# A change to a kernel

A Trainium2 kernel in raw Bass. Each change is traced through the code before it is run; then its result is given, and at the end why.

## The inputs

From the reference program:

~~~python
D_MODEL = 1024
BATCH = 1
SEQ = 512
DEPTH = 1
CTX_LEN = 256
GRID_W = 64
N_HEADS = 8
HEAD_DIM = 64
D_ATT = N_HEADS * HEAD_DIM
WIN_ROWS_MAX = 8
WIN_COLS = 16
D_CONV = 512
CONV_WIDTH = 31
N_GROUPS = 4
EXPERTS_PER_GROUP = 8
N_EXPERTS = N_GROUPS * EXPERTS_PER_GROUP
TOP_K_IN_GROUP = 2
D_EXPERT = 512
MOE_BLOCK = 128
NORM_EPS = 1e-6
NEG_INF = -1e30
Q0 = 0
K0 = Q0 + D_ATT
V0 = K0 + D_ATT
GLU0 = V0 + D_ATT
GA0 = GLU0 + 2 * D_CONV
GB0 = GA0 + D_MODEL
D_IN = GB0 + D_MODEL
MIX_WIDTH = D_MODEL
POOL_WIDTH = MIX_WIDTH // 2
POOL_WINDOWS = (2, 4, 8, 16)
N_POOL_GROUPS = len(POOL_WINDOWS)
POOL_GROUP_WIDTH = POOL_WIDTH // N_POOL_GROUPS
ATTN_WIDTH = MIX_WIDTH - POOL_WIDTH
N_HEADS_2 = ATTN_WIDTH // HEAD_DIM
IN_WIDTH = POOL_WIDTH + 3 * ATTN_WIDTH + N_HEADS_2
D_FF = 4 * D_MODEL
BLOCK_Q = 128
LN_EPS = 1e-5
NEG_INF_2 = -1e30
ALPHA = float((2.0 * DEPTH) ** 0.25)
BETA = float((8.0 * DEPTH) ** -0.25)
_drawn_inputs = setup_inputs
def setup_inputs(seed=0):
    out = dict(first_inputs(seed))
    for name, value in second_inputs(seed + 1).items():
        if name != "x":
            out[name + "_2"] = value
    return out
def setup_inputs(seed=0):
    import zlib
    import numpy as np
    out = dict(_drawn_inputs(seed))
    spreads = {}
    factors = {'ctx': 2.951,
     'b_mod': 4.598,
     'norm_mix': 8.0,
     'rpb': 8.0,
     'conv_b': 8.0,
     'conv_ln_g': 8.0,
     'conv_ln_b': 8.0,
     'norm_ffn': 3.773,
     'b_router_group': 8.0,
     'b_router_expert': 8.0,
     'final_norm': 2.734,
     'b_f_2': 64.0,
     'pool_scale_2': 3.064,
     'ln2_b_2': 2.667}
    for name, (base, spread) in spreads.items():
        noise = np.random.default_rng([zlib.crc32(name.encode()), seed]).standard_normal(out[name].shape)
        drawn = base * np.exp(spread * noise) if base else spread * noise
        out[name] = __import__('jax').numpy.asarray(drawn.astype(out[name].dtype))
    for name, factor in factors.items():
        out[name] = (out[name] * factor).astype(out[name].dtype)
    return out
~~~

## The kernel

This version passes the check below. Parts that the changes do not touch are left out, as marked.

~~~python
from contextlib import ExitStack
import concourse.bass as bass
from concourse import mybir
F32 = mybir.dt.float32
F32R = mybir.dt.float32r
I32 = mybir.dt.int32
U32 = mybir.dt.uint32
ALU = mybir.AluOpType
ACT = mybir.ActivationFunctionType
AX = mybir.AxisListType
P = 128
D = 1024
SEQ = 512
CTX = 256
KC = D // P
# ... lines 16 to 20 left out
LN_EPS = 1e-5
# ... lines 22 to 38 left out
def mixer_stage(nc, cst, x_mid, mod_col, cols, flex, g_hi, g_lo, vals, kq, spare, stream, split, halves, route, w,
                dram, sems, kept_sems, expert_landed):
    used = []
    with ExitStack() as ctx:
        def sb(name, shape, dt=F32):
            return ctx.enter_context(nc.sbuf_tensor("mixer_" + name, shape, dt))
        def sem(name):
            used.append(sems.enter_context(nc.semaphore("mixer_" + name)))
            return used[-1]
        def kept_sem(name):
            return kept_sems.enter_context(nc.semaphore("mixer_" + name))
        bank = [ctx.enter_context(nc.psum_tensor(f"mixer_bank{i}", [P, 512], F32)) for i in range(8)]
        ident, ones = cst["ident"], cst["ones"]
# ... lines 52 to 58 left out
        c_wide = sb("c_wide", [P, D])
# ... lines 60 to 72 left out
        V_BMOD, V_NORM, V_CB, V_CG, V_CO = 0, 48, 56, 60, 64
        early = [vals[:, 2048:4096], flex[:, 2048:4096], flex[:, 0:2048], kq[:, 0:2048],
# ... lines 75 to 94 left out
        mean_t, rstd = flex[:, 4096:4608], flex[:, 4608:5120]
# ... lines 96 to 100 left out
        offset = table[:, 2724:2760]
# ... lines 102 to 125 left out
        def reads_upto(engine, t):
            return sum(1 for (s, _) in TILES[:t + 1] if READER[names[s]] == engine)
# ... lines 128 to 145 left out
        BY_DVE = (4, 5, 6, 3, 7)
# ... lines 147 to 196 left out
        scaled = sem("scaled")
        athi_done = sem("athi_done")
        atlo_done = sem("atlo_done")
        mean_ready = sem("mean_ready")
        cent_ready = sem("cent_ready")
        csq_ready = sem("csq_ready")
        ysum_ready = sem("ysum_ready")
# ... lines 204 to 210 stand in the diff
        cvlo_done = sem("cvlo_done")
        ga_done = sem("ga_done")
        gb_done = sem("gb_done")
        m_done = sem("m_done")
# ... lines 215 to 226 left out
        rstd_ready = sem("rstd_ready")
# ... lines 228 to 258 left out
        def _(sp):
            sp.dma_start(cols[:], w["cols"]).then_inc(cols_landed, 16)
            sp.dma_start(c_wide[:], w["c_wide"][:, 0:D]).then_inc(c_landed[0], 16)
            def early_unit(u):
                if u in BY_PE:
                    sp.dma_start(as_k8(early[u]), w_mod[:, :, 256 * u:256 * u + 256]).then_inc(early_landed[u], 16)
                else:
                    sp.dma_start(early[u].rearrange("p (f k) -> p f k", f=2), w_mod_t[u])\
# ... lines 267 to 294 left out
            sp.dma_start(cctx_wide, w["c_wide"][:, D:2 * D]).then_inc(c_landed[1], 16)
# ... lines 296 to 302 left out
            for r, (kind, idx) in enumerate(RING):
                if r < 2:
                    continue
# ... lines 306 to 310 left out
                if kind == "mod":
                    sp.dma_start(raw[r % 2].rearrange("p (f k) -> p f k", f=2), w_mod_t[idx])\
                      .then_inc(raw_landed[r % 2], 16)
                    continue
# ... lines 315 to 328 left out
        def _(pool):
            n = [0]
            def step(ins):
                n[0] += 1
                ins.then_inc(pool_step, 1)
                pool.wait_ge(pool_step, n[0])
            pool.memset(ones[:], 1.0).then_inc(ident_ready, 1)
# ... lines 336 to 345 left out
            pool.wait_ge(early_done, 4 * len(BY_DVE))
# ... lines 347 to 364 left out
        def _(act):
# ... lines 366 to 370 left out
            for c in range(KC):
                act.wait_ge(xt_landed[c // 4], 16)
                act.activation(sq_lat[:, c, :], x_mid[:, c, :], ACT.Square).then_inc(xsq_ready, 1)
# ... lines 374 to 380 left out
            act.activation(rs_col[:], rs_col[:], ACT.Sqrt).then_inc(xstd_ready, 1)
            def h_pair(p):
                act.wait_ge(s1_ready, p + 1)
                for c in (2 * p, 2 * p + 1):
# ... lines 385 to 387 left out
                    act.activation(tmp[c % 2], x_mid[:, c, :], ACT.Identity, scale=s1[:, c:c + 1],
# ... lines 389 to 402 left out
            def read_tile(t):
# ... lines 404 to 414 left out
                else:
                    dst, view = kqv_tile(s, k, t)
                    ins = act.activation(dst, view, ACT.Copy, scale=HD ** -0.5 if name == "q" else 1.0)
                ins.then_inc(read_act, 1)
            for s in range(10):
# ... lines 420 to 426 left out
                if s == 1:
                    act.wait_ge(ct_landed, 16)
                    for c in range(KC):
                        act.activation(sq_ctx[:, c, :], ctx_t[:, c, :], ACT.Square).then_inc(xsq_ready, 1)
                if s == 2:
                    act.wait_ge(xvar_ready, 2)
                    act.activation(rs_ctx, rs_ctx, ACT.Sqrt).then_inc(xstd_ready, 1)
                    for c in range(KC, 2 * KC):
                        ctx_high(c)
            def probabilities(n):
                act.wait_ge(m_ready, n + 1)
                for e in range(2):
                    at = 2 * n + e
                    act.activation(s_t[n % 2][e], s_t[n % 2][e], ACT.Exp, bias=m_neg[:, at:at + 1],
                                   accum_out=r_sum[:, at:at + 1]).then_inc(p_ready, 1)
            def normalised(n):
                act.wait_ge(rinv_ready, n + 1)
                for e in range(2):
                    at = 2 * n + e
                    act.activation(s_t[n % 2][e], s_t[n % 2][e], ACT.Identity, scale=r_inv[:, at:at + 1])\
                       .then_inc(scaled, 1)
# ... lines 448 to 462 left out
            def conv_silu():
                act.wait_ge(cn_ready, 4)
                for c in range(4):
                    act.activation(y_conv[:, c, :], y_conv[:, c, :], ACT.Silu,
                                   scale=cols[:, V_CG + c:V_CG + c + 1], bias=cols[:, V_CO + c:V_CO + c + 1])\
# ... lines 468 to 473 left out
            for n in range(N_IT + 2):
# ... lines 475 to 481 left out
                    att_high(ATT_SPLIT[n])
                if n == 8:
                    for c in range(4):
                        act.wait_ge(cent_ready, c + 1)
# ... lines 486 to 492 stand in the diff
                    read_tile(GATE0 + t)
                    if t % 2:
                        high(12 + t // 2)
                if n == N_IT:
# ... lines 497 to 506 left out
            def residual(c):
                act.wait_ge(read_dve, reads_upto("dve", first_tile[22] + c))
                if c < KC - 1:
                    act.activation(xs[:, c, :], x_mid[:, c, :], ACT.Identity, scale=s2[:, c:c + 1]).then_inc(xs_done, 1)
                if c >= 3:
                    act.wait_ge(rsum_done, c - 2)
                act.activation(sq_new[c % 2] if c else sq_sum, x_mid[:, c, :], ACT.Square).then_inc(rsq_done, 1)
# ... lines 514 to 526 left out
            act.activation(r_std, r_std, ACT.Sqrt).then_inc(rstd_ready, 1)
        @block.vector
        def _(dve):
            n_step = [0]
            def step(ins):
                n_step[0] += 1
                ins.then_inc(dve_step, 1)
                dve.wait_ge(dve_step, n_step[0])
            sums = [0]
            def unit_sum(u, f, which):
# ... lines 537 to 541 left out
                dve.tensor_tensor_reduce(junk[k % 2], early[u][:, 1024 * f:1024 * f + 1024],
                                         (c_wide[:], cctx_wide)[which], 1.0, 0.0, ALU.mult, ALU.add,
                                         early_sum[:, 2 * u + f, which:which + 1]).then_inc(early_done, 1)
            def low(s):
                r = ring_pos["split", s]
                dve.wait_ge(hi_done, s + 1)
                dve.tensor_tensor(w_lo[s % 2][:], raw[r % 2], w_hi[s % 2][:].bitcast(F32), ALU.subtract)\
# ... lines 549 to 551 left out
            def pair_columns(p):
                dve.wait_ge(early_done, sums[0])
                if p in BY_PE:
                    dve.wait_ge(pe_mod_done, BY_PE.index(p) + 1)
# ... lines 556 to 568 left out
            def h_low(c):
                dve.wait_ge(hhi_done, c + 1)
                dve.tensor_tensor(h_lo[:, c, :], tmp[c % 2], h_hi[:, c, :].bitcast(F32), ALU.subtract)\
# ... lines 572 to 585 left out
            dve.tensor_scalar(rs_col[:], bank[5][:, 0:TC], 1.0 / D, NORM_EPS, ALU.mult, ALU.add).then_inc(xvar_ready, 1)
            unit_sum(4, 1, 0)
            dve.wait_ge(xstd_ready, 1)
            step(dve.reciprocal(rs_col[:], rs_col[:]))
# ... lines 590 to 628 left out
            def ctx_low(c):
                dve.wait_ge(hhi_done, c + 1)
                dve.scalar_tensor_tensor(out=gc_lo[:, c - KC, :], in0=tmp[c % 2][:, 0:CTX],
                                         scalar=mod_ctx[:, c - KC:c - KC + 1], in1=gc_hi[:, c - KC, :].bitcast(F32),
                                         op0=ALU.add, op1=ALU.subtract).then_inc(hlo_done, 1)
            def ctx_columns():
                dve.wait_ge(early_done, 4 * len(BY_DVE))
# ... lines 636 to 643 left out
            ctx_sums = [(u, f) for u in BY_DVE for f in range(2)]
# ... lines 645 to 670 left out
            for s in range(10):
# ... lines 672 to 681 left out
                if s == 2:
                    dve.wait_ge(xssq_ready, 2)
                    dve.tensor_scalar(rs_ctx, bank[4][:, 0:CTX], 1.0 / D, NORM_EPS, ALU.mult, ALU.add)\
                        .then_inc(xvar_ready, 1)
                    dve.wait_ge(xstd_ready, 2)
                    step(dve.reciprocal(rs_ctx, rs_ctx))
# ... lines 688 to 708 left out
            def inverse_sums(n):
                dve.wait_ge(p_ready, 2 * n + 2)
                dve.reciprocal(r_inv[:, 2 * n:2 * n + 2], r_sum[:, 2 * n:2 * n + 2]).then_inc(rinv_ready, 1)
# ... lines 712 to 727 left out
            def att_low(pair):
# ... lines 729 to 731 left out
                dve.tensor_tensor(g_lo[:, pair, :], att[pair] if pair < 2 else bank[4][:],
                                  g_hi[:, pair, :].bitcast(F32), ALU.subtract)\
                    .then_inc(atlo_done, 1)
            dve.wait_ge(table_landed, 16)
            for n in range(N_IT + 2):
# ... lines 737 to 764 left out
                if n == TAPS_IT + 1:
                    dve.wait_ge(mean_ready, 1)
                    step(dve.tensor_scalar(mean_t, bank[5][:], 1.0 / 512, None, ALU.mult))
                if n in (TAPS_IT + 1, TAPS_IT + 2):
                    if n == TAPS_IT + 1:
                        dve.wait_ge(tap_done, len(taps))
                    for c in range(2 * (n - TAPS_IT - 1), 2 * (n - TAPS_IT)):
                        dve.tensor_tensor(y_conv[:, c, :], y_conv[:, c, :], mean_t, ALU.subtract)\
                           .then_inc(cent_ready, 1)
                if n == 9:
                    dve.wait_ge(cssq_ready, 1)
                    dve.tensor_scalar(rstd, bank[5][:], 1.0 / 512, NORM_EPS, ALU.mult, ALU.add)\
# ... lines 777 to 784 stand in the diff
                    att_low(ATT_SPLIT[n])
            for c in range(4):
                dve.wait_ge(cvhi_done, c + 1)
                dve.tensor_tensor(by_columns(g_lo[:, 4 + c, :]), by_rows(y_conv[:, c, :]),
                                  by_columns(g_hi[:, 4 + c, :].bitcast(F32)), ALU.subtract).then_inc(cvlo_done, 1)
# ... lines 790 to 797 left out
            def merged_low(c):
                dve.wait_ge(mhi_done, c + 1)
                dve.tensor_tensor(h_lo[:, c, :], m[:, c, :], h_hi[:, c, :].bitcast(F32), ALU.subtract)\
# ... lines 801 to 812 left out
            for s in range(18, NS):
                if s == 22:
                    router_offset()
                if s == 23:
                    dve.wait_ge(offset_ready, 1)
                    dve.tensor_tensor(offset, bank[6][:, 0:36], b_router, ALU.add)
# ... lines 819 to 851 left out
            dve.tensor_scalar(r_std, bank[5][:, 0:TC], 1.0 / D, NORM_EPS, ALU.mult, ALU.add).then_inc(rvar_ready, 1)
            dve.wait_ge(rstd_ready, 1)
            step(dve.reciprocal(r_std, r_std))
# ... lines 855 to 857 left out
            dve.tensor_tensor(logits, logits, offset.unsqueeze(1).to_broadcast([P, TC, 36]), ALU.add)
        @block.tensor
        def _(pe):
            pe.wait_ge(ident_ready, 1)
            pe.wait_ge(silu_ready, 1)
            def modulation(u):
                pe.wait_ge(early_landed[u], 16)
                for k in range(2):
                    for c in range(KC):
                        ins = pe.matmul(pe_sum[u][:, k, :], as_k8(early[u])[:, c, 128 * k:128 * k + 128],
# ... lines 868 to 871 left out
            for t in range(TC):
                ins = pe.matmul(bank[5][:, t:t + 1], sq_lat[:, 0, 128 * t:128 * t + 128], ones[:, 0:1],
# ... lines 874 to 876 left out
            pe.matmul(bank[4][:], ones[:], diag, start=True, stop=True).then_inc(rs_ready, 1)
# ... lines 878 to 906 left out
            def unit(s):
# ... lines 908 to 913 left out
                for t in range(first_tile[s], first_tile[s + 1]):
# ... lines 915 to 937 left out
                    if s == 22 and k == 0:
                        pe.wait_ge(shift_ready, 1)
                        pe.wait_ge(read_act, reads_upto("act", LAST0 - 1))
                        pe.matmul(bank[6][:, 0:36], ones[:], shift_sum, start=True, stop=True).then_inc(offset_ready, 1)
# ... lines 942 to 967 left out
            for s in range(2, 10):
                unit(s)
                if s == 2:
                    pe.wait_ge(xn_done, KC)
                    for c in range(KC):
                        pe.wait_ge(xsq_ready, KC + c + 1)
                        ins = pe.matmul(bank[4][:, 0:CTX], ones[:], sq_ctx[:, c, :], start=(c == 0),
# ... lines 975 to 999 left out
            def turn(n):
                pe.wait_ge(scaled, 2 * n + 2)
# ... lines 1002 to 1024 left out
            for n in range(N_IT + 2):
# ... lines 1026 to 1032 left out
                if n == TAPS_IT + 1:
                    pe.wait_ge(ysum_ready, 3)
                    pe.matmul(bank[5][:], ones[:], sq[:, 0, :], start=True, stop=True).then_inc(mean_ready, 1)
                if n == 9:
                    pe.wait_ge(csum_ready, 3)
                    pe.matmul(bank[5][:], ones[:], sq[:, 0, :], start=True, stop=True).then_inc(cssq_ready, 1)
# ... lines 1039 to 1043 left out
            for part, (sem_of, count, src) in enumerate(((rsum_done, KC - 2, sq_sum), (rsq_done, KC, sq_new[1]))):
                pe.wait_ge(sem_of, count)
                for t in range(TC):
                    ins = pe.matmul(bank[5][:, t:t + 1], src[:, 128 * t:128 * t + 128], ones[:, 0:1],
# ... lines 1048 to 1051 left out
def moe_stage(nc, cst, x_mid, mod_col, work, rest, vals, token_one, kq, spare, stream, split, landed, route, w, dram,
              sems, past_sems, in_landed):
    with ExitStack() as ctx:
        def sb(name, shape, dt=F32):
            return ctx.enter_context(nc.sbuf_tensor("moe_" + name, shape, dt))
# ... lines 1057 to 1067 left out
        def sem(name):
            return sems.enter_context(nc.semaphore("moe_" + name))
        bank = [ctx.enter_context(nc.psum_tensor(f"moe_bank{i}", [P, 512], F32)) for i in range(8)]
        ident, ones = cst["ident"], cst["ones"]
# ... lines 1072 to 1240 left out
            def step(ins):
                n[0] += 1
                ins.then_inc(pool_step, 1)
                pool.wait_ge(pool_step, n[0])
# ... lines 1245 to 1289 left out
        def _(act_e):
            for n in range(2 * TC):
                act_e.wait_ge(xst_ready, n + 1)
                act_e.activation(h2_rows[:, n // 2, 512 * (n % 2):512 * (n % 2) + 512], bank[4 + n % 4][:], ACT.Identity,
                                 scale=r_std[:, n // 2:n // 2 + 1]).then_inc(xst_evac, 1)
# ... lines 1295 to 1299 left out
            act_e.activation(gexp[:], gexp[:], ACT.Exp)
            act_e.activation(e2[:], e2[:], ACT.Exp).then_inc(gexp_ready, 1)
            def turn(at):
# ... lines 1303 to 1314 left out
                for half in range(2):
                    act_e.activation(y_hi[:, 512 * half:512 * half + 512], bank[6 + half][:], ACT.Identity,
                                     scale=gate_column(at)).then_inc(yhi_done, 1)
# ... lines 1318 to 1326 left out
        def _(dve):
            n = [0]
            def step(ins):
                n[0] += 1
                ins.then_inc(dve_step, 1)
                dve.wait_ge(dve_step, n[0])
# ... lines 1333 to 1341 left out
            step(dve.tensor_scalar(g_one[:], g_one[:], 1.0, -NEG, ALU.subtract, ALU.mult))
# ... lines 1343 to 1376 left out
            dve.tensor_tensor(gexp[:], logits[:, :, 0:4], gmax[:].unsqueeze(2).to_broadcast(by_group), ALU.subtract)
            dve.tensor_tensor(e2[:], emax[:, :, 1:2].rearrange("p t o -> p (t o)"),
                              emax[:, :, 0:1].rearrange("p t o -> p (t o)"), ALU.subtract).then_inc(gd_ready, 1)
# ... lines 1380 to 1383 left out
            def late_blocks():
# ... lines 1385 to 1389 left out
                step(dve.tensor_tensor_scan(more_end[:], ones[:, 0:32], more[:], 0.0, ALU.mult, ALU.add))
                step(dve.tensor_tensor(first[:], more_end[:], more[:], ALU.subtract))
# ... lines 1392 to 1425 left out
            def token_gates():
# ... lines 1427 to 1429 left out
                step(dve.reciprocal(p_group[:], p_group[:]))
                step(dve.reciprocal(den[:], den[:]))
# ... lines 1432 to 1452 left out
            def y_low(at):
                for half in range(2):
                    part_of = slice(512 * half, 512 * half + 512)
                    dve.wait_ge(yhi_done, 2 * turn_no(at) + (half + 1))
                    dve.scalar_tensor_tensor(out=y_lo[:, part_of], in0=bank[6 + half][:], scalar=gate_column(at),
                                             in1=y_hi[:, part_of].bitcast(F32), op0=ALU.mult, op1=ALU.subtract)\
# ... lines 1459 to 1511 left out
        def _(pe):
# ... lines 1513 to 1523 left out
            pe.matmul(bank[2][:, 0:256], ones[:], all_chosen, start=True, stop=True)
# ... lines 1525 to 1637 left out
def second_stage(nc, cst, x, mod_col, vec, g_rows, g_hi, g_lo, vals, kq, in_landed, w, dram, out):
    used = []
    with ExitStack() as ctx:
        def sb(name, shape, dt=F32):
            return ctx.enter_context(nc.sbuf_tensor("second_" + name, shape, dt))
        def sem(name):
            used.append(ctx.enter_context(nc.semaphore("second_" + name)))
            return used[-1]
        bank = [ctx.enter_context(nc.psum_tensor(f"second_bank{i}", [P, 512], F32)) for i in range(8)]
        ident, ones = cst["ident"], cst["ones"]
# ... lines 1648 to 1654 left out
        def tile(a, n):
            return thirds[a // 4096][:, a % 4096:a % 4096 + n]
# ... lines 1657 to 1664 left out
        s_odd, att_even = kq[:, 4096:5120], vals[:, 4096:4608]
        s_t = [[tile(6144 + 512 * e, 512) for e in range(2)], [s_odd[:, 512 * e:512 * e + 512] for e in range(2)]]
        pt_t = pooled[0:2]
        forget = [g_rows[:, 4096 * (h % 2) + 2048 + 512 * (h // 2):4096 * (h % 2) + 2560 + 512 * (h // 2)]
                  for h in range(HEADS)]
# ... lines 1670 to 1676 stand in the diff
        wf_lo = sb("wf_lo", [P, KC, HEADS], F32R)
        r_col = sb("r_col", [P, TC])
        w_pool = tile(11264, 512).rearrange("p (g d) -> p g d", g=4)
        b_forget = sb("b_forget", [HEADS, 1])
        z = att_even[0:HEADS, :]
# ... lines 1682 to 1701 left out
        rstd_ready = sem("rstd_ready")
        rcol_ready = sem("rcol_ready")
        xn_done = sem("xn_done")
        sq_ready = sem("c_sq_ready")
# ... lines 1706 to 1712 stand in the diff
        raw_landed = [in_landed] + [sem(f"c_landed{i}") for i in range(1, RAWC)]
        first_raw = g_rows[:, 2048:4096].rearrange("p (k n) -> p k n", k=KC)
        hi_done = sem("c_hi_done")
        lo_done = sem("c_lo_done")
# ... lines 1717 to 1740 left out
        athi_done = sem("cathi_done")
        atlo_done = sem("catlo_done")
        mix_used = sem("mix_used")
        xp_ready = sem("xp_ready")
# ... lines 1745 to 1751 stand in the diff
        square_done = sem("square_done")
        hidhi_done = sem("hidhi_done")
        hidlo_done = sem("hidlo_done")
        down_ready = sem("down_ready")
# ... lines 1756 to 1793 left out
        def _(sp):
# ... lines 1795 to 1804 left out
                      .then_inc(raw_landed[n % RAWC], 16)
            with sp.Fori(0, 4) as g:
                for j in range(8):
                    sp.wait_ge(lo_done, loop_unit(g, j) + 1)
                    src = w_up[:, :, bass.ds(1024 * g + 256 * j, 256)] if j < 4 else \
# ... lines 1810 to 1816 stand in the diff
        def _(pool):
            n = [0]
            def step(ins):
                n[0] += 1
                ins.then_inc(pool_step, 1)
                pool.wait_ge(pool_step, n[0])
# ... lines 1823 to 1840 left out
        def _(act):
            def split_hi(landed, slot):
                act.wait_ge(raw_landed[slot % RAWC], landed)
                act.activation(w_hi[slot % SPC][:], raw[slot % RAWC][:], ACT.Copy).then_inc(hi_done, 1)
            def first_hi(n):
# ... lines 1846 to 1851 stand in the diff
                act.activation(x_hi[:, c, :], x[:, c, :], ACT.Identity, scale=vec["final_norm"][:, c:c + 1])\
                   .then_inc(xhi_done, 1)
                act.activation(sq[:, c, :], x[:, c, :], ACT.Square).then_inc(sq_ready, 1)
            act.wait_ge(side_landed, 32)
# ... lines 1856 to 1863 stand in the diff
            act.wait_ge(act_step, 1)
            act.activation(az, az, ACT.Ln, bias=1.0).then_inc(ln_ready, 1)
            for n in range(4, WOVEN // 2 + 2):
                first_hi(n)
            def pooled_high(g):
                act.wait_ge(py_ready, g + 1)
                act.activation(g_hi[:, g, :], bank[5 if g else 4][:], ACT.Identity,
                               scale=vec["pool_scale"][:, g:g + 1]).then_inc(ghi_done, 1)
            pooled_high(0)
            pooled_high(1)
            def probabilities(n):
                m = 128 * (4 - n % 4)
                act.wait_ge(mb_ready, n + 1)
                for e in range(2):
                    at = 2 * n + e
                    act.activation(s_t[n % 2][e][:, 0:m], s_t[n % 2][e][:, 0:m], ACT.Exp, bias=m_bias[:, at:at + 1],
                                   accum_out=r_sum[:, at:at + 1]).then_inc(p_ready, 1)
            def normalised(n):
                m = 128 * (4 - n % 4)
                act.wait_ge(rinv_ready, n + 1)
                for e in range(2):
                    at = 2 * n + e
                    act.activation(s_t[n % 2][e][:, 0:m], s_t[n % 2][e][:, 0:m], ACT.Identity, scale=r_inv[:, at:at + 1])\
# ... lines 1887 to 1905 left out
                if n >= 5 and n % 4 == 1:
                    att_high(n // 4 - 1)
                for u in splits_after(n):
                    first_hi(u)
            def loop_hi(j):
# ... lines 1911 to 1916 stand in the diff
                    if c < 5:
                        act.wait_ge(cent_ready, 5 * turn + c + 1)
                    else:
                        act.wait_ge(*added(turn, c))
# ... lines 1921 to 1929 stand in the diff
                    if turn == 0:
                        act.wait_ge(x_ready, c + 1)
                        act.activation(x_hi[:, c, :], x[:, c, :], ACT.Copy).then_inc(xhi_done, 1)
            norm_part(0, vec["ln1_g"], vec["ln1_b"])
            def group(g, first):
                for j in range(8):
# ... lines 1936 to 1941 left out
                    for k in range(2):
                        if 1 <= j <= 4:
# ... lines 1944 to 1948 left out
                            act.activation(g_hi[:, t, :], relu_t[k], ACT.Square).then_inc(hidhi_done, 1)
# ... lines 1950 to 1952 left out
            norm_part(1, vec["ln2_g"], vec["ln2_b"])
        @block.vector
        def _(dve):
            n_step = [0]
            def step(ins):
                n_step[0] += 1
                ins.then_inc(dve_step, 1)
                dve.wait_ge(dve_step, n_step[0])
            def split_lo(n, slot):
                dve.wait_ge(hi_done, n + 1)
                dve.tensor_tensor(w_lo[slot % SPC][:], raw[slot % RAWC][:], w_hi[slot % SPC][:].bitcast(F32),
                                  ALU.subtract).then_inc(lo_done, 1)
# ... lines 1965 to 1968 left out
            dve.tensor_tensor(w_lo[0][:], first_raw, w_hi[0][:].bitcast(F32), ALU.subtract).then_inc(lo_done, 1)
# ... lines 1970 to 1973 left out
            def x_low(n):
                c = n % KC
                dve.wait_ge(xhi_done, n + 1)
                dve.tensor_tensor(x_lo[:, c, :], x[:, c, :], x_hi[:, c, :].bitcast(F32), ALU.subtract)\
                   .then_inc(xlo_done, 1)
            for c in range(KC):
                dve.wait_ge(xhi_done, c + 1)
                dve.scalar_tensor_tensor(out=x_lo[:, c, :], in0=x[:, c, :], scalar=vec["final_norm"][:, c:c + 1],
                                         in1=x_hi[:, c, :].bitcast(F32), op0=ALU.mult, op1=ALU.subtract)\
                   .then_inc(xlo_done, 1)
            dve.wait_ge(wfhi_done, 1)
            dve.tensor_tensor(wf_lo[:], w_forget[:], wf_hi[:].bitcast(F32), ALU.subtract).then_inc(wflo_done, 1)
# ... lines 1986 to 1988 left out
            dve.wait_ge(pair_ready, 4)
            dve.tensor_tensor(sq[:, 0, :], sq[:, 0, :], sq[:, 2, :], ALU.add)
            step(dve.tensor_tensor(sq[:, 4, :], sq[:, 4, :], sq[:, 6, :], ALU.add))
            dve.tensor_tensor(sq[:, 0, :], sq[:, 0, :], sq[:, 4, :], ALU.add).then_inc(sum_ready, 1)
# ... lines 1993 to 2000 stand in the diff
                k, src = t % 2, bank[bank_no(t)]
                c = 2 * half + k
                dve.wait_ge(acc_ready, t + 1)
                if kind == "v":
                    ins = dve.tensor_tensor(v_t[:, 2 * k:2 * k + 2, 256 * half:256 * half + 256],
# ... lines 2006 to 2008 left out
                elif kind == "q":
                    ins = dve.scalar_tensor_tensor(out=q_t[:, c, :], in0=src[:], scalar=HD ** -0.5, in1=rstd[:],
                                                   op0=ALU.mult, op1=ALU.mult)
                else:
                    ins = dve.tensor_tensor((u_t if kind == "u" else k_t)[:, c, :], src[:], rstd[:], ALU.mult)
# ... lines 2014 to 2019 left out
            step(dve.tensor_tensor(z[:], bank[4][0:HEADS, :], rstd[0:HEADS, :], ALU.mult))
# ... lines 2021 to 2024 left out
            step(dve.reciprocal(inv_count[:], inv_count[:]))
            def pool_sums(g):
                dve.wait_ge(acc_used, 4)
                step(dve.tensor_tensor_scan(cum, ones[:, 0:1].to_broadcast([P, SEQ]), u_t[:, g, :], 0.0,
                                            ALU.mult, ALU.add))
            def pool_windows(g):
                win = 2 << g
                step(dve.tensor_tensor(diff[:, win:SEQ], cum[:, win:SEQ], cum[:, 0:SEQ - win], ALU.subtract))
                step(dve.tensor_tensor(diff[:, 0:win], cum[:, 0:win], inv_count[:, 0:win], ALU.mult))
            def pool_rest(g):
                win = 2 << g
                dve.scalar_tensor_tensor(out=pooled[g][:, win:SEQ], in0=diff[:, win:SEQ], scalar=1.0 / win,
                                         in1=u_t[:, g, win:SEQ], op0=ALU.mult, op1=ALU.subtract)
                dve.tensor_tensor(pooled[g][:, 0:win], diff[:, 0:win], u_t[:, g, 0:win], ALU.subtract)\
                   .then_inc(pooled_ready, 1)
            def pooled_low(g):
                dve.wait_ge(ghi_done, g + 1)
                dve.scalar_tensor_tensor(out=g_lo[:, g, :], in0=bank[5 if g else 4][:],
                                         scalar=vec["pool_scale"][:, g:g + 1],
                                         in1=g_hi[:, g, :].bitcast(F32), op0=ALU.mult, op1=ALU.subtract)\
                   .then_inc(glo_done, 1)
            def forget_sums():
                dve.wait_ge(ln_ready, 1)
                step(dve.scalar_tensor_tensor(out=z[:], in0=z[:], scalar=0.0, in1=az, op0=ALU.min,
                                              op1=ALU.subtract))
                step(dve.tensor_tensor_scan(cf, ones[0:HEADS, 0:1].to_broadcast([HEADS, SEQ]), z[:], 0.0,
# ... lines 2051 to 2067 left out
            def whole_maximum(n):
# ... lines 2069 to 2084 left out
                dve.tensor_tensor(m_bias[:, 2 * n:2 * n + 2], c, m_all[:, 2 * n:2 * n + 2], ALU.subtract)\
                    .then_inc(mb_ready, 1)
            def inverse_sums(n):
                dve.wait_ge(p_ready, 2 * n + 2)
                dve.reciprocal(r_inv[:, 2 * n:2 * n + 2], r_sum[:, 2 * n:2 * n + 2]).then_inc(rinv_ready, 1)
# ... lines 2090 to 2095 left out
            def att_low(pair):
                dve.wait_ge(athi_done, pair + 1)
                dve.tensor_tensor(g_lo[:, 4 + pair, :], bank[4][:], g_hi[:, 4 + pair, :].bitcast(F32),
                                  ALU.subtract).then_inc(atlo_done, 1)
# ... lines 2100 to 2110 left out
            for n in range(N_IT + 2):
# ... lines 2112 to 2138 left out
                if n < KC:
                    dve.scalar_tensor_tensor(out=x[:, n, :], in0=x[:, n, :], scalar=vec["final_norm"][:, n:n + 1],
                                             in1=rstd[:], op0=ALU.mult, op1=ALU.mult).then_inc(xn_done, 1)
# ... lines 2142 to 2151 left out
            def statistics(turn, c):
                if c in (1, 3):
                    x_pair(turn, c // 2)
                elif c == 4:
                    dve.wait_ge(shift_ready, turn + 1)
                    step(dve.tensor_scalar(shift_t, (bank[4], bank[0])[turn][:], 1.0 / 512, None, ALU.mult))
                    dve.wait_ge(*added(turn, 4))
                    for q in range(5):
                        dve.tensor_tensor(x[:, q, :], x[:, q, :], shift_t, ALU.subtract).then_inc(cent_ready, 1)
                    for q in range(5, KC):
                        ins = dve.tensor_tensor(x[:, q, :], x[:, q, :], shift_t, ALU.subtract)
                    step(ins)
                elif c == 5:
                    x_pair(turn, 2)
                    square_pair(turn + 1, 0)
                    square_pair(turn + 1, 1)
                elif c == 6:
                    square_pair(turn + 1, 2)
# ... lines 2170 to 2194 stand in the diff
                if t == TAIL0 + 5:
                    split_lo(loop_unit(0, 0), 0)
            norm_part(0)
            split_lo(loop_unit(0, 1), 1)
# ... lines 2199 to 2204 left out
            def group(g, first=False, last=False):
                for j in range(8):
                    if j >= (2 if first else 1):
                        split_lo(loop_unit(g, j), j)
                    for k in range(2):
                        if 1 <= j <= 4:
# ... lines 2211 to 2215 left out
                            dve.tensor_tensor(g_lo[:, t, :], hid_t[k], g_hi[:, t, :].bitcast(F32), ALU.subtract)\
# ... lines 2217 to 2224 left out
                    down_added(g, c)
                    if last:
                        statistics(1, c)
            group(0, first=True)
# ... lines 2229 to 2235 stand in the diff
            def shift_sums(turn):
                for p in range(2):
                    pe.wait_ge(xp_ready, 4 * turn + p + 1)
                    ins = pe.matmul((bank[4], bank[0])[turn][:], ones[:], pair_t[p], start=(p == 0), stop=(p == 1))
                ins.then_inc(shift_ready, 1)
            def norm_sums(turn):
# ... lines 2242 to 2244 left out
                pe.matmul(means, ones[:], pair_t[2], start=True, stop=False)
                for p in range(2):
                    pe.wait_ge(pair_ready, 4 * turn + 4 + p + 1)
                    pe.matmul(squares, ones[:], sq[:, 2 * p, :], start=(p == 0), stop=False)
                pe.wait_ge(xp_ready, 4 * turn + 4)
                pe.matmul(means, ones[:], pair_t[3], start=False, stop=True).then_inc(mean_ready, 1)
                for p in range(2, 4):
                    pe.wait_ge(pair_ready, 4 * turn + 4 + p + 1)
                    ins = pe.matmul(squares, ones[:], sq[:, 2 * p, :], start=False, stop=(p == 3))
# ... lines 2254 to 2294 left out
            for n in range(WOVEN // 2):
                pe.wait_ge(lo_done, RAWC + n + 1)
                if n == 0:
# ... lines 2298 to 2303 left out
                    continue
                for t in (2 * n, 2 * n + 1):
# ... lines 2306 to 2309 left out
                    if t == 2:
                        pe.wait_ge(sum_ready, 1)
                        pe.matmul(bank[5][:], ones[:], sq[:, 0, :], start=True, stop=True).then_inc(ssq_ready, 1)
                if n == 1:
                    forget_logits()
                if n == 2:
                    pe.wait_ge(rstd_ready, 1)
                    for t in range(TC):
                        ins = pe.matmul(bank[6][:, t:t + 1], rstd[0:1, 128 * t:128 * t + 128], ones[0:1, 0:1],
# ... lines 2319 to 2405 left out
            def group(g, last=False):
                for j in range(8):
                    pe.wait_ge(lo_done, RAWC + loop_unit(g, j) + 1)
                    if j == 0:
# ... lines 2410 to 2415 left out
                        continue
                    if j == 4:
# ... lines 2418 to 2424 left out
                        continue
# ... lines 2426 to 2442 left out
def build_program(nc, w, out):
    with ExitStack() as ctx:
        def sb(name, shape):
            return ctx.enter_context(nc.sbuf_tensor(name, shape, F32))
        cst = {"ident": sb("ident", [P, P]), "ones": sb("ones", [P, P])}
# ... lines 2448 to 2450 left out
        vec = {"norm_ffn": cols[:, 68:76], "final_norm": cols[:, 76:84], "pool_scale": cols[:, 84:88],
               "ln1_g": cols[:, 88:96], "ln1_b": cols[:, 96:104], "ln2_g": cols[:, 104:112],
               "ln2_b": cols[:, 112:120]}
# ... lines 2454 to 2459 left out
        dram = {"h2": nc.dram_tensor("h2_rows_dram", [SEQ, D], F32),
                "cf": nc.dram_tensor("forget_dram", [1, HEADS, SEQ], F32),
                "shift": nc.dram_tensor("shift_dram", [1, D], F32)}
        with nc.sbuf_tensor("vals", [P, 9 * SEQ], F32) as vals:
# ... lines 2464 to 2466 left out
        kq = ctx.enter_context(nc.sbuf_tensor("kq", [P, 5120], F32))
# ... lines 2468 to 2480 left out
        second_stage(nc, cst, x_mid, mod_col, vec, work, g_hi, g_lo, vals, kq, in_landed, w, dram, out)
# ... lines 2482 to 2484 left out
def bias_table(rpb):
    import numpy as np
    out = np.full((16, 8, HEADS, 3, 32, 8), NEG, np.float32)
    for kind, (q0, k0) in enumerate(((0, 0), (16, 8), (48, 32))):
        for cq in range(16):
            start = min(max(q0 + cq - WIN // 2, 0), GRID - WIN)
            for ck in range(32):
                if not start <= k0 + ck < start + WIN:
                    continue
# ... lines 2494 to 2497 left out
def kernel(**inputs):
# ... lines 2499 to 2504 left out
    given["x_tc"] = given["x_t"].reshape(D, 8, GRID).transpose(0, 2, 1).reshape(D, SEQ)
# ... lines 2506 to 2522 left out
    out = nc.dram_tensor("out_dram", (D, SEQ), F32, kind="ExternalOutput").ap()
    build_program(nc, args, out)
    r = run_bass_kernel_spmd(nc, [arrays], core_ids=[0])
    return np.ascontiguousarray(r.results[0]["out_dram"].T).reshape(1, SEQ, D)
~~~

## The check

Each version is built for the chip and then run in the instruction-level simulator with its race detector on. The run must end, and the outputs must be finite and agree with the reference within bounds. A version can fail by a data race, a semaphore race, a deadlock, NaN or inf, wrong values, a read of memory that it has not written, or a refusal by the build. The simulator fills memory that was never written with NaN and refuses most reads of bytes that still belong to an earlier tile. The race detector takes semaphore waits and drains, with what follows from them, as order. Queue order serves between TensorE's matmuls and transposes, except in the row-tile case below; on another engine it does not order a compute instruction's write after an earlier compute instruction's read, whatever the distance. It also counts as data races, when nothing orders them, two engines on one PSUM bank and 32-partition quadrant, reads included; two matmuls from different row tiles of one tiling mode into one bank and quadrant; and two Pool instructions in which different Q7 cores both read or both write the same 16 partitions, the cores being counted from each operand's start partition. A wait on an engine's compute instruction covers its earlier compute instructions. Most reads of SBUF or PSUM bytes last written under another tensor's name are refused, padding included.

## Change 1, to the kernel above

~~~diff
--- before.py
+++ after.py
@@ -204,7 +204,8 @@
         csum_ready = sem("csum_ready")
         cssq_ready = sem("cssq_ready")
         cvar_ready = sem("cvar_ready")
-        cstd_ready = sem("cstd_ready")
+        cln_ready = sem("cln_ready")
+        crstd_ready = sem("crstd_ready")
         cn_ready = sem("cn_ready")
         silu_done = sem("silu_done")
         cvhi_done = sem("cvhi_done")
@@ -486,7 +487,9 @@
                         act.activation(sq[:, c, :], y_conv[:, c, :], ACT.Square).then_inc(csq_ready, 1)
                 if n == 10:
                     act.wait_ge(cvar_ready, 1)
-                    act.activation(rstd, rstd, ACT.Sqrt).then_inc(cstd_ready, 1)
+                    act.activation(rstd, rstd, ACT.Ln).then_inc(cln_ready, 1)
+                    act.wait_ge(cln_ready, 1)
+                    act.activation(rstd, rstd, ACT.Exp, scale=-0.5).then_inc(crstd_ready, 1)
                 if n == N_IT + 1:
                     conv_high()
                 for t in tiles_done_in(n):
@@ -777,8 +780,7 @@
                        .then_inc(cvar_ready, 1)
                 if 11 <= n < 15:
                     part = slice(128 * (n - 11), 128 * (n - 11) + 128)
-                    dve.wait_ge(cstd_ready, 1)
-                    step(dve.reciprocal(rstd[:, part], rstd[:, part]))
+                    dve.wait_ge(crstd_ready, 1)
                     dve.tensor_tensor(y_conv[:, :, part], y_conv[:, :, part],
                                       rstd[:, part].unsqueeze(1).to_broadcast([P, 4, 128]), ALU.mult).then_inc(cn_ready, 1)
                 if n in ATT_SPLIT:
@@ -1670,7 +1672,9 @@
         relu_t = [tile(512 * i, 512) for i in range(2)]
         hid_t = [tile(1024 + 512 * i, 512) for i in range(2)]
         pair_t = [tile(512 * p, 512) for p in range(4)]
-        shift_t, mean_t, mean_sq = tile(2048, 512), tile(2560, 512), tile(3072, 512)
+        shift_t, mean_sq = tile(2048, 512), tile(3072, 512)
+        BY_DVE = (2, 5)
+        table_in = sb("c_table_in", [P, 1])
         rstd = sb("c_rstd", [P, SEQ])
         w_forget = sb("w_forget", [P, KC, HEADS])
         wf_hi = sb("wf_hi", [P, KC, HEADS], F32R)
@@ -1706,7 +1710,8 @@
         sum_ready = sem("c_sum_ready")
         ssq_ready = sem("c_ssq_ready")
         var_ready = sem("c_var_ready")
-        std_ready = sem("c_std_ready")
+        vln_ready = sem("c_vln_ready")
+        msq_ready = sem("c_msq_ready")
         x_ready = sem("cx_ready")
         xhi_done = sem("cxhi_done")
         xlo_done = sem("cxlo_done")
@@ -1745,7 +1750,8 @@
         shift_ready = sem("shift_ready")
         mean_ready = sem("mean_ready")
         cent_ready = sem("cent_ready")
-        scaled = sem("scaled")
+        mean_off = sem("mean_off")
+        xv_ready = sem("xv_ready")
         u_ready = sem("u_ready")
         hid_ready = sem("hid_ready")
         relu_done = sem("relu_done")
@@ -1810,7 +1816,10 @@
                         w_down[bass.ds(g, 1), :, :, 256 * (j - 4):256 * (j - 4) + 256]
                     sp.dma_start(raw[j % RAWC][:], src).then_inc(raw_landed[j % RAWC], 16)
             for c in range(KC):
-                sp.wait_ge(x_ready, KC + c + 1)
+                if c in BY_DVE:
+                    sp.wait_ge(xv_ready, BY_DVE.index(c) + 1)
+                else:
+                    sp.wait_ge(x_ready, KC + c + 1 - sum(q < c for q in BY_DVE))
                 sp.dma_start(out[128 * c:128 * c + 128, :], x[:, c, :]).then_inc(out_stored, 16)
             sp.wait_ge(out_stored, 16 * KC)
         @block.gpsimd
@@ -1846,6 +1855,11 @@
                 if n >= SPC:
                     act.wait_ge(acc_ready, tiles_upto(n - SPC + 1))
                 split_hi(16 * (n // RAWC + 1), n)
+            def inverse_root(turn):
+                act.wait_ge(var_ready, turn + 1)
+                act.activation(rstd[:], rstd[:], ACT.Ln).then_inc(vln_ready, 1)
+                act.wait_ge(vln_ready, turn + 1)
+                act.activation(rstd[:], rstd[:], ACT.Exp, scale=-0.5).then_inc(rstd_ready, 1)
             act.wait_ge(in_landed, 16)
             act.activation(w_hi[0][:], first_raw, ACT.Copy).then_inc(hi_done, 1)
             for c in range(KC):
@@ -1856,8 +1870,7 @@
             act.activation(wf_hi[:], w_forget[:], ACT.Copy).then_inc(wfhi_done, 1)
             first_hi(1)
             first_hi(2)
-            act.wait_ge(var_ready, 1)
-            act.activation(rstd[:], rstd[:], ACT.Sqrt).then_inc(std_ready, 1)
+            inverse_root(0)
             first_hi(3)
             act.wait_ge(az_ready, 1)
             act.activation(az, az, ACT.Exp, scale=-1.0).then_inc(act_step, 1)
@@ -1911,6 +1924,7 @@
                 act.wait_ge(acc_ready, TAIL0 + 4 * j + 4)
                 split_hi(loop_landed(0, j), j)
             def norm_part(turn, gain, offset):
+                act.activation(table_in[:], ones[:, 0:1], ACT.Ln)
                 for c in range(KC):
                     if turn == 0 and c == 5:
                         loop_hi(0)
@@ -1921,9 +1935,12 @@
                     act.activation(sq[:, c, :], x[:, c, :], ACT.Square).then_inc(sq_ready, 1)
                 if turn == 0:
                     loop_hi(1)
-                act.wait_ge(var_ready, turn + 2)
-                act.activation(rstd[:], rstd[:], ACT.Sqrt).then_inc(std_ready, 1)
+                act.wait_ge(mean_ready, turn + 1)
+                act.activation(mean_sq, (bank[4], bank[0])[turn][:], ACT.Square, scale=1.0 / D).then_inc(msq_ready, 1)
+                inverse_root(turn + 1)
                 for c in range(KC):
+                    if turn == 1 and c in BY_DVE:
+                        continue
                     act.wait_ge(u_ready, KC * turn + c + 1)
                     act.activation(x[:, c, :], x[:, c, :], ACT.Identity, scale=gain[:, c:c + 1],
                                    bias=offset[:, c:c + 1]).then_inc(x_ready, 1)
@@ -1993,8 +2010,6 @@
             split_lo(2, 2)
             dve.wait_ge(ssq_ready, 1)
             dve.tensor_scalar(rstd[:], bank[5][:], 1.0 / D, NORM_EPS, ALU.mult, ALU.add).then_inc(var_ready, 1)
-            dve.wait_ge(std_ready, 1)
-            dve.reciprocal(rstd[:], rstd[:]).then_inc(rstd_ready, 1)
             dve.wait_ge(rstd_ready, 1)
             def read_tile(t):
                 kind, half = UNITS[t // 2]
@@ -2170,25 +2185,35 @@
                 elif c == 7:
                     x_pair(turn, 3)
                     square_pair(turn + 1, 3)
-            def norm_part(turn):
+            def norm_part(turn, gain=None, offset=None):
+                mean, square = ((bank[4], bank[5]), (bank[0], bank[1]))[turn]
+                def centred(c):
+                    dve.scalar_tensor_tensor(out=x[:, c, :], in0=mean[:], scalar=-1.0 / D, in1=x[:, c, :],
+                                             op0=ALU.mult, op1=ALU.add).then_inc(mean_off, 1)
                 dve.wait_ge(mean_ready, turn + 1)
-                step(dve.tensor_scalar(mean_t, (bank[4], bank[0])[turn][:], 1.0 / D, None, ALU.mult))
-                step(dve.tensor_tensor(mean_sq, mean_t, mean_t, ALU.mult))
-                step(dve.tensor_scalar(mean_sq, mean_sq, LN_EPS, None, ALU.subtract))
+                centred(0)
+                centred(1)
                 dve.wait_ge(ssq_ready, turn + 2)
-                dve.scalar_tensor_tensor(out=rstd[:], in0=(bank[5], bank[1])[turn][:], scalar=1.0 / D, in1=mean_sq,
-                                         op0=ALU.mult, op1=ALU.subtract).then_inc(var_ready, 1)
-                dve.wait_ge(std_ready, turn + 2)
-                step(dve.reciprocal(rstd[:], rstd[:]))
-                step(dve.tensor_tensor(mean_t, mean_t, rstd[:], ALU.mult))
+                dve.wait_ge(msq_ready, turn + 1)
+                step(dve.scalar_tensor_tensor(out=rstd[:], in0=square[:], scalar=1.0 / D, in1=mean_sq,
+                                              op0=ALU.mult, op1=ALU.subtract))
+                dve.tensor_scalar(rstd[:], rstd[:], LN_EPS, None, ALU.add).then_inc(var_ready, 1)
+                early = KC if turn else 6
+                for c in range(2, early):
+                    centred(c)
+                dve.wait_ge(rstd_ready, turn + 2)
                 for c in range(KC + 2):
                     if c < KC:
-                        dve.tensor_tensor(x[:, c, :], x[:, c, :], rstd[:], ALU.mult).then_inc(scaled, 1)
-                    if 1 <= c <= KC:
-                        dve.wait_ge(scaled, KC * turn + c)
-                        dve.tensor_tensor(x[:, c - 1, :], x[:, c - 1, :], mean_t, ALU.subtract).then_inc(u_ready, 1)
+                        dve.wait_ge(mean_off, KC * turn + c + 1)
+                        dve.tensor_tensor(x[:, c, :], x[:, c, :], rstd[:], ALU.mult).then_inc(u_ready, 1)
+                    if early <= c + 5 < KC:
+                        centred(c + 5)
                     if turn == 0 and c >= 2:
                         x_low(KC + c - 2)
+                    if turn == 1 and c - 1 in BY_DVE:
+                        dve.wait_ge(u_ready, KC + c)
+                        dve.tensor_scalar(x[:, c - 1, :], x[:, c - 1, :], gain[:, c - 1:c], offset[:, c - 1:c],
+                                          ALU.mult, ALU.add).then_inc(xv_ready, 1)
             for t in range(TAIL0, TAIL0 + KC):
                 mixed(t)
                 statistics(0, t - TAIL0)
@@ -2229,7 +2254,7 @@
             with dve.Fori(0, 2) as g:
                 group(g + 1)
             group(3, last=True)
-            norm_part(1)
+            norm_part(1, vec["ln2_g"], vec["ln2_b"])
         @block.tensor
         def _(pe):
             pe.sem_inc(down_ready, 8)
~~~

### Trace

1. The hunks, in order.
- Mixer: `cstd_ready` becomes `cln_ready` and `crstd_ready`.
- Mixer ScalarE, n == 10: Sqrt on `rstd` becomes Ln, a wait, then Exp with scale -0.5.
- Mixer VectorE, n = 11..14: waits on `crstd_ready`; the stepped reciprocal is removed.
- Second stage: `mean_t` is removed; `BY_DVE = (2, 5)` and the tensor `table_in` [P, 1] are added.
- `std_ready` becomes `vln_ready` and `msq_ready`.
- `scaled` becomes `mean_off` and `xv_ready`.
- SP: the output stores wait on `xv_ready` or on a recounted `x_ready`.
- ScalarE: new `inverse_root(turn)`, using `var_ready`, `vln_ready`, `rstd_ready`.
- ScalarE: the first Sqrt becomes `inverse_root(0)`.
- ScalarE `norm_part`: a leading Ln of `ones[:, 0:1]` into `table_in`.
- ScalarE `norm_part`: Square of bank[4] or bank[0] into `mean_sq`, then `inverse_root(turn + 1)`; chunks 2 and 5 are skipped in turn 1.
- VectorE: the first reciprocal and its `rstd_ready` increment are removed.
- VectorE `norm_part`: `centred(c)` reads bank[4] or bank[0] directly; new variance, scaling and affine code.
- `norm_part(1)` gets gain and offset.

2. Mixer `rstd`. VectorE writes it at n == 9 and raises `cvar_ready`; ScalarE waits for 1. Ln and Exp are separated by `act.wait_ge(cln_ready, 1)`. VectorE waits `crstd_ready >= 1` before each multiply, with `part` = 0:128, ..., 384:512. The argument of Ln is a sum of squares over 512 plus 1e-6, so it is positive, and exp(-0.5 ln v) is v^-0.5. The removed `step` separated successive multiplies, but these write disjoint column ranges of `y_conv`. The centring writes to `y_conv` are covered by the chain `cent_ready`, Square, `cssq_ready`, `cvar_ready`, `crstd_ready`. This part is ordered.

3. `rstd_ready` and `var_ready` in the second stage. ScalarE now raises `rstd_ready` three times: `inverse_root(0)`, `(1)`, `(2)`. VectorE waits for 1, then `turn + 2` = 2 and 3; TensorE waits for 1 at n == 2. `var_ready` rises once after `ssq_ready >= 1` and once per `norm_part`, and `inverse_root` waits for 1, 2, 3. `vln_ready` is raised and awaited on ScalarE with the same numbers. Each semaphore has one incrementing engine, and the counts agree.

4. `table_in`. It is written twice on ScalarE and never read. Between the two writes lies a wait on `vln_ready`, which is raised by a later ScalarE compute instruction, and a wait on an engine's compute instruction covers its earlier compute instructions. `ones` is set by Pool in the mixer stage, and Ln(1) = 0 is finite. The tensor adds 4 bytes per partition before padding.

5. `mean_sq` = `tile(3072, 512)`. The writer moves from VectorE to ScalarE, behind `mean_ready >= turn + 1`; the reader is the variance instruction, behind `dve.wait_ge(msq_ready, turn + 1)`. The turn 1 write follows the turn 0 read through `var_ready >= 2`. Other users of those bytes are left out of the listing.

6. The mean bank. In turn 0 it is bank[4], in turn 1 bank[0]. TensorE finishes it with `pe.matmul(means, ones[:], pair_t[3], start=False, stop=True).then_inc(mean_ready, 1)`. Two engines now wait on that one increment:
- ScalarE: `act.wait_ge(mean_ready, turn + 1)`, then `act.activation(mean_sq, (bank[4], bank[0])[turn][:], ACT.Square, scale=1.0 / D)`.
- VectorE: `dve.wait_ge(mean_ready, turn + 1)`, then `centred(0)` and `centred(1)`, each with `in0=mean[:]`.

Both operands are the whole [128, 512] bank, so all four quadrants are shared. In the passing version only VectorE read this bank here.

7. Is the ScalarE read ordered with `centred(0)` and `centred(1)`? VectorE's first wait on the Square is `dve.wait_ge(msq_ready, turn + 1)`, which stands after both calls. It orders `centred(2)` onward, not the first two. In the other direction, ScalarE's printed waits before the Square are `cent_ready`, `added(turn, c)` and, in turn 0 only, those of `loop_hi(0)` and `loop_hi(1)`: `acc_ready >= TAIL0 + 4` and `acc_ready >= TAIL0 + 8`, each with a `raw_landed` count. None is `mean_off`. `cent_ready` comes from `statistics`, which VectorE runs before `norm_part`. The next split on VectorE, `split_lo(loop_unit(0, 1), 1)`, comes after `norm_part(0)`. In turn 1 `loop_hi(1)` is absent, so nothing stands between the last chunk's Square and the wait on `mean_ready >= 2`. ScalarE's first wait on VectorE work issued after the centring is `var_ready`, inside `inverse_root`, after the bank read. No printed line orders the two reads.

8. The Trainium skill, page "PSUM — Partial Sum Buffer", states that two engines on one bank and quadrant at once raise a collision error, a ScalarE read against a VectorE read included, and that colliding readers mostly get wrong data. The check counts such a pair as a data race. The pair is unordered on every schedule, first on bank[4] in turn 0 and again on bank[0] in turn 1.

9. `centred` order and counts. Turn 0 has `early` = 6: chunks 0..5 come before the loop. At c = 0, 5 is below 6, so there is no call; c = 1 gives `centred(6)`, c = 2 gives `centred(7)`, and c = 3 gives 8, out of range. The multiply of chunk 6 waits `mean_off >= 7`, raised at c = 1; chunk 7 waits for 8, raised at c = 2. Turn 1 has `early` = 8, all eight come before the loop, and the waits run 9..16. There is no cycle. `centred(0)` writes `x[:, 0, :]` earlier than before, but `mean_ready` follows `xp_ready >= 4 * turn + 4`; the bodies of `x_pair` and `square_pair` are left out, so the order against ScalarE's Square reads of `x` is not settled here.

10. Values. Before: x·rstd − mean·rstd, with variance sq/D − (mean² − eps). After: (x − sum/D)·rstd, with variance sq/D − (sum/D)² + eps. These agree. Each `scalar_tensor_tensor` has one PSUM input, which is legal for VectorE. The `step` separates the two writes of `rstd`.

11. Output waits. In turn 1 ScalarE raises `x_ready` for chunks 0, 1, 3, 4, 6, 7, giving 9..14. SP computes c = 0: 9, c = 1: 10, c = 3: 12 − 1 = 11, c = 4: 12, c = 6: 15 − 2 = 13, c = 7: 14. For chunk 2, at c = 3, VectorE waits `u_ready >= 11`, the multiply of chunk 2; for chunk 5, at c = 6, it waits for 14. `xv_ready` reaches 1 and 2 as SP expects. Gain and offset are both fp32 pointer scalars.

12. Release of the mean bank. In turn 0 its last read is now `centred(7)`, inside the scaling loop. TensorE's next write to bank[4] lies in lines left out, so this remains open and would come later than step 7.

13. Weighing. Counts, values and operands hold. The certain fault is the unordered pair of PSUM reads of steps 6 to 8: ScalarE's Square against `centred(0)` and `centred(1)`, first on bank[4] in `norm_part(0)`. The open points of steps 9 and 12 would be of the same kind. The forecast is a data race, a PSUM bank conflict.

Verdict before the run: it fails with a data race (chance of passing: 4 in 100).

### Result

The version failed with a data race.

~~~text
PsumBankConflict: PSUM bank conflict (core 0): Activation READ(second_bank4) and the earlier DVE READ(second_bank4) both use PSUM bank 4, partitions 0-31, and nothing orders them: the earlier instruction is DVE instruction #1111 and engine Activation is only synchronized with DVE instructions through #1108.
Prior Instruction I-8254 : DVE TensorScalarPtr out=[dt.float32@x_mid_set+512:[[4096, 128], [1, 512]]] in=[dt.float32@second_bank4_set:[[512, 128], [1, 512]], -0.0009765625, dt.float32@x_mid_set+512:[[4096, 128], [1, 512]]] op0=AluOpType.mult reverse0=False op1=AluOpType.add reverse1=False apply_transpose=False is_tensor_scalar_addr=False is_scalar_tensor_tensor=True is_tensor_tensor_scan=False negate_second_output=False  update:S[second_mean_off]++1
Current Instruction I-7499 : ACT Activation wait:S[second_mean_ready]>=1 out=[dt.float32@vals_set+3072:[[4608, 128], [1, 512]]] in=[dt.float32@second_bank4_set:[[512, 128], [1, 512]], 0, 0.0009765625, 0] func=ActivationFunctionType.Square  update:S[second_c_msq_ready]++1
~~~

## Trying a fix

Step 7 found this fault: I-7499 is the Square on `second_bank4` at `mean_ready` 1, and I-8254, DVE #1111, is `centred(1)`; Activation is synchronized only through #1108. Waiting for `msq_ready` before `centred(0)` orders both turns and adds no wait to the path.

~~~diff
--- before.py
+++ after.py
@@ -2192,8 +2192,8 @@
                                              op0=ALU.mult, op1=ALU.add).then_inc(mean_off, 1)
                 dve.wait_ge(mean_ready, turn + 1)
+                dve.wait_ge(msq_ready, turn + 1)
                 centred(0)
                 centred(1)
                 dve.wait_ge(ssq_ready, turn + 2)
-                dve.wait_ge(msq_ready, turn + 1)
                 step(dve.scalar_tensor_tensor(out=rstd[:], in0=square[:], scalar=1.0 / D, in1=mean_sq,
                                               op0=ALU.mult, op1=ALU.subtract))
~~~

Every `centred` read now follows the Square on `bank[4]` and `bank[0]`. The Square needs no result of a `centred` call, so the moved wait closes no cycle, and no count changes. What remains is the release of `bank[4]`: `centred(6)` and `centred(7)` read it inside the loop, and a TensorE write in left-out lines may wait only for an earlier chunk. `centred(7)` does stand before the first `x_low`, which makes a pass more likely than not. Chance of passing: 77 in 100.

The patched version passed the check.

The pass confirms that the order between the Square and the first `centred` calls cures the fault; the patched version was not run on a chip. "adds no wait to the path" is false: `centred(0)` and `centred(1)` now wait for the Square and give up their overlap with it. `dve.wait_ge(mean_ready, turn + 1)` stays, though the moved wait implies it. The forecast's risk on `bank[4]` was a guess at left-out lines, and the check reported no fault there.

## Why change 1 failed

The deciding rule comes from the check: two engines on one PSUM bank and quadrant need an order, even when both only read. The Trainium skill, page "PSUM — Partial Sum Buffer", agrees: such a pair raises a collision error and colliding readers mostly get wrong data, so a chip is harmed too when the reads overlap. Before the change only VectorE read the mean at this point.

The trace in hindsight. Steps 6 and 7 decided it, and they hold: two engines are released by one `mean_ready` increment, and the `msq_ready` wait stands after `centred(0)` and `centred(1)`.

Steps 5, 9 and 12 rested on left-out lines and said so. The patched version keeps the ScalarE write of `mean_sq` and the late `centred(7)` read of bank[4], so the checker accepts those two: the bytes of `mean_sq` and TensorE's reuse of bank[4]. It does not settle step 9 for the failing version: the moved wait on `msq_ready` also covers ScalarE's earlier Square reads of `x`, so in the patched version it orders the early `centred` writes after them by itself.

The bank[0] conflict in turn 1 follows from the same lines, but the message does not show it, and it was not run on its own. The moved wait removes it too.

To carry over. When a change lets a second engine read a PSUM bank, check that each pair of accesses by the two engines to the same bank and 32-partition quadrant is ordered, one after the other's completion, by a direct wait or through a chain of waits. Both waiting on the matmul's semaphore orders each after TensorE but not against each other.
